# A change to a kernel

A Trainium2 kernel in raw Bass. Each change is traced through the code before it is run; then its result is given, and at the end why.

## The inputs

From the reference program:

~~~python
D_MODEL = 1024
BATCH = 1
SEQ = 512
DEPTH = 2
GRID_W = 64
CTX_LEN = 256
N_EVEN = (DEPTH + 1) // 2
N_ODD = DEPTH // 2
NORM_EPS = 1e-6
N_MOD = 6
SSD_WIDTH = D_MODEL
SSD_HEAD_DIM = 64
SSD_HEADS = SSD_WIDTH // SSD_HEAD_DIM
SSD_STATE = 128
SSD_GROUPS = 2
SSD_CONV = 3
SSD_CHUNK = 128
SSD_XBC = SSD_WIDTH + 2 * SSD_GROUPS * SSD_STATE
DT_PROJ_SCALE = 0.1
HY_WIDTH = D_MODEL
HY_SHORT = 3
HY_BANDS = 16
HY_EMB = 1 + 2 * HY_BANDS
HY_FFN = 64
HY_FAST_DECAY = 0.3
HY_SLOW_DECAY = 1.5
HY_DECAY_TARGET = 1e-2
COL_XBC = SSD_WIDTH
COL_DT = COL_XBC + SSD_XBC
COL_HY = COL_DT + 2 * SSD_HEADS
IN_COLS = COL_HY + 3 * HY_WIDTH
MIX_WIDTH = SSD_WIDTH + HY_WIDTH
ATTN_HEAD_DIM = 64
ATTN_Q_HEADS = 16
ATTN_KV_HEADS = 4
ATTN_GROUP = ATTN_Q_HEADS // ATTN_KV_HEADS
ATTN_Q_WIDTH = ATTN_Q_HEADS * ATTN_HEAD_DIM
ATTN_KV_WIDTH = ATTN_KV_HEADS * ATTN_HEAD_DIM
QKV_COLS = ATTN_Q_WIDTH + 2 * ATTN_KV_WIDTH
ATTN_SCALE = ATTN_HEAD_DIM ** -0.5
WINDOW = 128
ATTN_BLOCK = 128
~~~

The reference program's inputs, by name, type and shape:

~~~text
x: float32 [1, 512, 1024]
c: float32 [1, 1024]
ctx: float32 [1, 256, 1024]
c_ctx: float32 [1024]
ada_w: float32 [2, 1024, 6144]
ada_b: float32 [2, 6144]
norm1_g: float32 [2, 1024]
norm2_g: float32 [2, 1024]
hy_in_w: float32 [1, 1024, 5664]
ssd_conv_w: float32 [1, 3, 1536]
ssd_conv_b: float32 [1, 1536]
ssd_dt_bias: float32 [1, 2, 16]
ssd_a_log: float32 [1, 2, 16]
ssd_d: float32 [1, 16]
ssd_norm_g: float32 [1, 1024]
hy_conv_w: float32 [1, 3, 3072]
hy_conv_b: float32 [1, 3072]
hy_w1: float32 [1, 33, 64]
hy_b1: float32 [1, 64]
hy_w2: float32 [1, 64, 64]
hy_b2: float32 [1, 64]
hy_w3: float32 [1, 64, 64]
hy_b3: float32 [1, 64]
hy_w4: float32 [1, 64, 2048]
hy_freq: float32 [1, 3, 64]
hy_bias: float32 [1, 1024]
hy_out_w: float32 [1, 2048, 1024]
attn_qkv_w: float32 [1, 1024, 1536]
attn_sinks: float32 [1, 16]
attn_out_w: float32 [1, 1024, 1024]
ffn_w_in: float32 [2, 1024, 5632]
ffn_w_out: float32 [2, 2816, 1024]
final_g: float32 [1024]
~~~

## The kernel

This version passes the check below. Parts that the changes do not touch are left out, as marked.

~~~python
import concourse.bass as bass
import numpy as np
from concourse import mybir
from contextlib import ExitStack
D = 1024
LAT, CTX = 512, 256
TOK = LAT + CTX
P = 128
KT = D // P
HEADS, HD, GROUPS, STATE = 16, 64, 2, 128
XBC_BLKS = (D + 2 * GROUPS * STATE) // P
HY_FFN, HY_BANDS = 64, 16
# ... lines 13 to 15 left out
FB = FFN // P
FH = FB // 2
# ... lines 18 to 23 left out
STEPS = 2 * TOK // P
SLOTS = 3
JT = 16
HALF = JT // 2
DOWN = (6, 5)
SEGS = ((0, LAT), (LAT, TOK))
# ... lines 30 to 36 left out
VEC_W = _at
# ... lines 38 to 51 left out
    for layer in range(2):
# ... lines 53 to 55 left out
        for half in range(2):
# ... lines 57 to 59 left out
JOBS, AT = weight_jobs()
def job_blocks(kind):
    return {"ada": 0, "out0": 1, "down": 1, "v": 0}.get(kind, 2)
def plan():
    used, turn, out, last = [0, 0, 1], 0, [], None
    for kind, layer, _ in JOBS:
# ... lines 66 to 69 left out
        for u in range(n):
            pair = u if n == 2 else turn
# ... lines 72 to 79 left out
PAIR = {g: n for n, g in enumerate([g for g, job in enumerate(JOBS) if job[0] == "ada"][::2])}
G0 = AT["out0"]
SPLIT = [g for g, job in enumerate(JOBS) if job[0] != "ada"]
NTH = {g: n for n, g in enumerate(SPLIT)}
def width(g, b):
    return DOWN[b] if JOBS[g][0] == "down" else HALF
def uses(u, g):
    return sum(p == u for blocks in PLAN[:g] for p, _ in blocks) + (u == 2)
def along(values, i):
    if isinstance(i, int):
# ... lines 90 to 93 left out
class Count:
# ... lines 95 to 104 left out
    def enter(self, i, per):
        self.i, self.per, self.base = i, per, self.n
        if not isinstance(i, int):
            self.first = True
# ... lines 109 to 112 left out
def build_kernel(nc, A, out):
# ... lines 114 to 119 left out
    with ctx:
        def sb(name, shape):
            return ctx.enter_context(nc.sbuf_tensor(name, shape, f32))
# ... lines 123 to 125 left out
        Xt = sb("residual", [P, KT * TOK])
        X = Xt[:, :].rearrange("p (k t) -> p k t", k=KT)
        hn_at = -(-nc.sbuf_base // 32) * 32
        HNt = sb("normed", [P, KT * TOK])
        w_at = -(-nc.sbuf_base // 32) * 32
        W = sb("weights", [P, SLOTS, JT, P])
# ... lines 132 to 137 stand in the diff
        r_at = -(-nc.sbuf_base // 32) * 32
        R = sb("phase", [P, 29184])
        wd_at = -(-nc.sbuf_base // 32) * 32
        WD = sb("w_dt", [P, KT, 32])
        spu_at = -(-nc.sbuf_base // 32) * 32
        SPU = sb("softplus_tmp", [P, 2, 192])
        def part(name, base, at, *dims):
            return nc.alloc_sbuf_tensor_at(name, [P, *dims], f32r, offset=base + 4 * at)
        WH = part("weights_hi", r_at, 26112, 2, HALF, P)
        WL = part("weights_lo", w_at, 0, SLOTS, JT, P)
        WDH, WDL = part("w_dt_hi", spu_at, 0, KT, 32), part("w_dt_lo", wd_at, 0, KT, 32)
        HNH0 = part("normed_first_hi", x_at, 0, KT, TOK)
        YGH = part("mixed_hi", r_at, 0, 2, KT, TOK)
        YGL = [part("ssd_lo", r_at, 18432, KT, TOK), part("hyena_lo", r_at, 12288, KT, TOK)]
        HNH = part("normed_hi", r_at, 16896, KT, TOK)
        HNL = part("normed_lo", hn_at, 0, KT, TOK)
        HIDH = part("hidden_hi", r_at, 0, FH, TOK)
        HIDL = part("hidden_lo", r_at, FH * TOK, FH, TOK)
# ... lines 156 to 158 left out
        T = Tt[:, :].rearrange("p (k t) -> p k t", k=4)
# ... lines 160 to 181 left out
        G = region(12288, KT, TOK)
# ... lines 183 to 191 left out
        SSA = Tt[:, 1024:2048].rearrange("p (a c) -> p a c", a=2)
# ... lines 193 to 226 left out
        PS = ctx.enter_context(nc.psum_tensor("psum", [P, 8, 512], f32))
        PSF = PS[:, :, :].rearrange("p b c -> p (b c)")
        def pair(u):
            return PSF[:, 1024 * u:1024 * u + TOK]
# ... lines 231 to 235 left out
        def vec(name, n, w=1):
            return V[:, _cols[name] + n:_cols[name] + n + w]
# ... lines 238 to 260 left out
        (fb_ready, mlp_mm, mlp_arg, mlp_red, mlp_sin,
# ... lines 262 to 270 left out
         n_rec, n_spread, kg_rec, kg_spread, inv_ready, sq_order, wdt_in, wdt_hi, wdt_lo, row_copied, flipped, sums_ready, n_summed, hn_hi, hid_hi, hid_ready, ssq_added, mix_hi, mix_lo, at_othi, at_otlo) = (sem(n) for n in names.split())
# ... lines 272 to 289 left out
        def job_turns(eng, name, count, body, chain=None, per=0, peel=0):
            first = AT[name]
# ... lines 292 to 307 left out
        def _(sp):
            def load(gs, i, old):
                s = gs[0] % SLOTS
                for b in range(2):
                    if old == "steps":
                        sp.wait_ge(s_y, 4 * STEPS)
# ... lines 314 to 316 left out
                    sp.dma_start(W[:, s, HALF * b:HALF * b + n, :],
                                 A["wall"][along(gs, i), :, HALF * b * P:(HALF * b + n) * P].rearrange(
                                     "p (t n) -> p t n", n=P)).then_inc(w_loaded[s][b], 16)
            def run(first, end, old):
                full = (end - first) // SLOTS
                def turn(i):
                    for r in range(SLOTS):
                        load([first + n * SLOTS + r for n in range(full)], i, old)
                loops(sp, full, turn)
                for g in range(first + full * SLOTS, end):
                    load([g], 0, old)
            cuts = {0, SLOTS, G0 + 2, G0 + SLOTS, len(JOBS)}
            for g in range(1, len(JOBS)):
                if (JOBS[g][0] == "down") != (JOBS[g - 1][0] == "down"):
                    cuts.add(g)
            cuts = sorted(cuts)
            for lo, hi in zip(cuts, cuts[1:]):
                run(lo, hi, "" if lo < SLOTS else "steps" if lo == G0 + 2 else "product")
# ... lines 335 to 338 left out
        def _(pe):
            mm = pe.matmul
            def half_ready(gs, i, b):
                if JOBS[gs[0]][0] == "ada":
                    pe.wait_ge(w_loaded[gs[0] % SLOTS][b], along([16 * (g // SLOTS + 1) for g in gs], i))
                else:
                    pe.wait_ge(w_lo, along([2 * NTH[g] + b + 1 for g in gs], i))
            def pair_ready(gs, i, b):
                u = PLAN[gs[0]][b][0]
                if PLAN[gs[0]][b][1] or len(gs) > 1:
                    pe.wait_ge(pair_free[u], along([PLAN[g][b][1] for g in gs], i))
                return u
            def tiles(gs, acc, b, n, rhs, segs, first, last, by_tile=None):
# ... lines 352 to 365 stand in the diff
                    half_ready(gs, i, b)
                    u = pair_ready(gs, i, b)
                    tiles(gs, pair(u), b, KT, rhs, segs, True, True, by_tile if b == 0 else None)
                    if b == 0 and between:
                        between()
            def one_block(gs, i, rhs, segs=SEGS, by_tile=None):
                u = pair_ready(gs, i, 0)
                n0 = width(gs[0], 0)
# ... lines 374 to 380 stand in the diff
                    s = jobs[0] % SLOTS
                    for b in range(2):
                        half_ready(jobs, i, b)
                        if part == b == 0 and not (len(gs) == 1 and PAIR[gs[0]] == 0):
                            pe.wait_ge(row_copied, along([PAIR[g] for g in gs], i))
                        for k in range(2):
                            ins = mm(PS[0:2, 6, :], CS[:, 4 * part + 2 * b + k, :],
# ... lines 388 to 390 left out
            def flips(gs, i):
                if PAIR[gs[0]] == 0:
                    pe.wait_ge(c_in, 16)
                pe.wait_ge(row_copied, along([PAIR[g] + 1 for g in gs], i))
                row = ROWS[PAIR[gs[-1]] >= 8]
                for q in range(4):
                    col = along([4 * JOBS[g][2] + 2 * q + 96 * JOBS[g][1] for g in gs], i)
# ... lines 398 to 403 stand in the diff
                    pe.wait_ge(sq_ready, k + 1)
                    for a, b in segs:
                        ins = mm(NP[:, a:b], C[:, ONES, :], T[:, k % 2, a:b], start=k == 0, stop=k == KT - 1)
                    ins.then_inc(sq_mm, 1)
            def norm_sum(n, segs=SEGS):
                tiles = segs[-1][1] // P
                pe.wait_ge(sums_ready, n + 1)
                for t in range(tiles):
                    ins = mm(NS[:, 2 * t:2 * t + 2], T[:, 3, t * P:t * P + P], C[:, ONES, 0:2],
# ... lines 413 to 415 left out
                for t in range(tiles):
                    ins = mm(NP[:, t * P:t * P + P], RS[1][:, 2 * t:2 * t + 1].broadcast_to([P, P]),
# ... lines 418 to 420 left out
            early = list(range(AT["ada_a"], AT["uv"], 2))
# ... lines 422 to 430 left out
            for layer in range(3):
                if layer:
                    pe.wait_ge(mlp_sin, layer)
                for a, b in SEGS:
                    if layer == 0:
                        ins = mm(PSF[0:64, a:b], W1S[0:HY_EMB, :], ZT[0:HY_EMB, a:b], start=True, stop=True)
                    else:
                        ins = mm(PSF[0:64, a:b], WS[0:64, layer - 1, :], HF[0:64, layer - 1, a:b],
# ... lines 439 to 443 left out
            for c in range(2):
                for t in range(6):
# ... lines 446 to 450 left out
                    for j in range(2):
                        ins = mm(PS[:, 2 * (n % 2) + j, :], HF[0:64, 2, t * P:t * P + P],
# ... lines 453 to 459 left out
                for q in range(8):
                    ins = mm(PS[:, 4, 2 * q:2 * q + 2], SSA[:, q // 4, P * (q % 4):P * (q % 4) + P],
# ... lines 462 to 464 left out
                for q in range(8):
                    ins = mm(PSF[:, 2048 + P * q:2048 + P * q + P],
                             KR[1][:, 2 * q:2 * q + 1].broadcast_to([P, P]), C[:, IDENT, :], start=True, stop=True)
                ins.then_inc(kg_spread, 1)
                for f in range(6):
# ... lines 470 to 472 left out
                    for j in range(2):
# ... lines 474 to 478 left out
                        for t in ts:
                            o = (t * 512 + f * P) if lat else (2048 + (t - 4) * 256 + (f - 4) * P)
                            ins = mm(PS[:, n % 4, :], tab[:, o:o + P], SD[:, j, t, :],
# ... lines 482 to 490 left out
            def transposes_u(i, first=False):
                pe.wait_ge(u_ready, i + 1)
                if not first:
                    pe.wait_ge(tp_copied, i)
                for t in range(6):
                    ins = pe.transpose(TP[:, t * P:t * P + P], T[:, 2, t * P:t * P + P], C[:, IDENT, :])
                ins.then_inc(tp_mm, 1)
            def uv(i, gs, between=None, by_tile=None):
                def work():
                    between()
# ... lines 501 to 507 stand in the diff
            transposes_u(7)
            pe.wait_ge(tp_copied, 8)
            pe.wait_ge(t4_in, 16)
            for c in range(2):
                for f in range(6):
# ... lines 513 to 519 left out
                    for j in range(2):
                        tab = C4[:, j, :]
                        for t in ts:
                            o = (t * 512 + f * P) if lat else (2048 + (t - 4) * 256 + (f - 4) * P)
                            ins = mm(PS[:, 2 * (n % 2) + j, :], tab[:, o:o + P],
# ... lines 525 to 528 left out
            for n in range(4):
# ... lines 530 to 533 left out
                for b in range(2):
# ... lines 535 to 537 left out
                    for f in range(4):
                        for q in range(2):
                            mm(TP[:, 0:LAT], KS[:, q, f, j * P:j * P + P], C4[:, q, f * 512:f * 512 + 512],
                               start=f == 0 and q == 0, stop=f == 3 and q == 1)
                    for f in range(2):
                        for q in range(2):
                            o = 2048 + f * 256
                            ins = mm(TP[:, LAT:TOK], KS[:, q, 4 + f, j * P:j * P + P], C4[:, q, o:o + 256],
# ... lines 546 to 554 left out
            for t in range(6):
                acc = PS[:, 4, 32 * t:32 * t + 32]
# ... lines 557 to 571 left out
            for n in range(6):
# ... lines 573 to 578 left out
                if n == 2:
# ... lines 580 to 583 left out
                    mm(PS[:, 6, 192:384], C[:, ONES, :], DTS[:, 192:384], start=True, stop=True).then_inc(dec_mm, 1)
# ... lines 585 to 588 left out
            for u in range(2):
                pe.wait_ge(pair_free[u], uses(u, AT["out0"]))
# ... lines 591 to 600 left out
            def segs(s, d, b):
                pe.wait_ge(s_at, s * 4 + (b + 1))
                at_least(s_exp, s * 4 + (b - 1))
                r = b % 2
                mm(PS[:, 2 * r, :], C[:, KGTJ if d == 0 else KLTJ, :], AT2[:, r, :], start=True, stop=True)
                mm(PS[:, 2 * r + 1, :], C[:, ONES, :], AT2[:, r, :], start=True, stop=True).then_inc(s_seg, 1)
            def heads(s, d, b):
                if b == 0:
                    pe.wait_ge(s_xdt, s + 1)
# ... lines 610 to 614 left out
                for h in range(4 * b, 4 * b + 4):
                    hh = h - 4 * b
                    acc = PSF[64 * (h % 2):64 * (h % 2) + 64, 3072 + P * (h // 2):3072 + P * (h // 2) + P]
                    mm(acc, XDT[d][:, 64 * h:64 * h + 64], LEB[:, r, hh * P:hh * P + P], start=True, stop=False)
                    ins = mm(acc, HST[:, d, 64 * h:64 * h + 64], LEB[:, r, 512 + hh * P:512 + hh * P + P],
                             start=False, stop=True)
                ins.then_inc(s_y, 1)
            def states(s, d, g):
# ... lines 623 to 625 left out
                mm(PS[:, 4, :], BST[d][:, 2 + g, :], XDE[:, 512 * g:512 * g + 512], start=True, stop=True) \
                    .then_inc(s_st, 1)
            def turn(s0, chunks, last):
                for d in range(2):
                    s = s0 + d
                    more = not (last and d == 1)
                    before = (not (isinstance(s, int) and s == 0)) and not (last and d == 1)
# ... lines 633 to 644 left out
                    if more:
                        segs(s + 1, 1 - d, 1)
                    if not last:
                        states(s, d, 0)
            products_cb(0, 0, 4)
# ... lines 650 to 665 stand in the diff
                for half in range(2):
                    name = f"{layer}{half}"
# ... lines 668 to 677 stand in the diff
            def rotated(b, n):
                read([AT["qkv"] + n // 2], 0, b, pe)
                if n:
                    pe.wait_ge(q_done, n)
                mm(PS[:, 6, :], C[:, ROT, :], T[:, b, 0:LAT], start=True, stop=True).then_inc(q_rot, 1)
# ... lines 683 to 689 stand in the diff
                acc = PSF[:, 2048 + 256 * t:2048 + 256 * t + 256] if t < 4 else PS[:, 7, 256 * (t - 4):256 * (t - 3)]
                for k in range(KT):
                    wh = WH[:, k // 4, 2 * (k % 4):2 * (k % 4) + 2, :].rearrange("p a b -> p (a b)")
                    wl = WL[:, g % SLOTS, 2 * k:2 * k + 2, :].rearrange("p a b -> p (a b)")
                    h, l = HNH[:, k, t * P:t * P + P], HNL[:, k, t * P:t * P + P]
                    mm(acc, h, wh, start=k == 0, stop=False)
                    prev = mm(acc, h, wl, start=False, stop=False)
                    ins = mm(acc, l, wh, start=False, stop=k == KT - 1)
# ... lines 698 to 705 left out
            def attend(i, first):
                pe.wait_ge(at_q, i + 1)
                def scores(n):
                    b, h = divmod(n, 4)
                    lo, hi = max(b - 1, 0) * P, min(b + 2, 4) * P
                    w = hi - lo
                    c0 = 512 - w
                    r = n % 2
                    if not (first and n < 2):
# ... lines 715 to 718 left out
                    mm(S[:, c0:512], q, KG[p0:p0 + 64, lo:hi], start=True, stop=False)
                    if b > 0:
                        mm(S[:, c0:c0 + P], C[:, IDENT, :], C[:, MLEFT, :], start=False, stop=b == 3)
                    if b < 3:
                        mm(S[:, 384:512], C[:, IDENT, :], C[:, MRIGHT, :], start=False, stop=True)
                    mm(S[:, 512:768], q, KG[p0:p0 + 64, LAT:TOK], start=True, stop=True).then_inc(at_s, 1)
                def flip(n):
# ... lines 726 to 728 left out
                    if not (first and n == 0):
# ... lines 730 to 734 left out
                def values(n):
                    b, h = divmod(n, 4)
                    lo, w = max(b - 1, 0), (min(b + 2, 4) - max(b - 1, 0)) + 2
# ... lines 738 to 773 left out
        def _(act):
# ... lines 775 to 779 left out
            act.dma_start(V[:, 0:VEC_W - 2], A["vec"]).then_inc(v_in, 16)
# ... lines 781 to 795 left out
            def copy_row(gs, i):
                act.wait_ge(blocks_done, along([2 * g + 4 for g in gs], i))
                first = len(gs) == 1 and PAIR[gs[0]] == 0
                if not first:
                    act.wait_ge(flipped, along([PAIR[g] for g in gs], i))
                run(ROWS[PAIR[gs[-1]] >= 8][0:2, :], PS[0:2, 6, :], ACT.Copy).then_inc(row_copied, 1)
# ... lines 802 to 811 left out
            for c in range(2):
# ... lines 813 to 822 left out
                run(KR[0], PS[:, 4, 0:16], ACT.Sqrt, scale=0.5, bias=vec("eps", 0)).then_inc(kg_root, 1)
                act.wait_ge(kg_spread, c + 1)
                if c:
                    act.dma_start(X[:, :, :], A["xT"]).then_inc(x_in, 16)
                    act.wait_ge(kd_ev, 12)
                run(INV[:, :, :], PS[:, 4:6, :], ACT.Copy).then_inc(inv_ready, 1)
# ... lines 829 to 834 stand in the diff
            def high_parts(muls, segs=SEGS, high=HNH):
                lo, hi = segs[0][0], segs[-1][1]
                for k in range(KT):
                    act.wait_ge(n_mul, muls + k + 1)
                    run(high[:, k, lo:hi], HN[:, k, lo:hi], ACT.Copy).then_inc(hn_hi, 1)
            act.wait_ge(n_summed, 1)
            root()
            high_parts(0, high=HNH0)
            def conv_first(gs, i, b, wname, bname, blk, tbuf, wait=None):
                act.wait_ge(blocks_done, along([2 * g + 1 + b for g in gs], i))
                if wait:
                    wait()
                u = PLAN[gs[0]][b][0]
                apart()
                run(T[:, tbuf, :], pair(u), Id, scale=blk(wname), bias=blk(bname)).then_inc(cv_act, 1)
            act.wait_ge(kd_mm, 24)
            act.dma_start(C4[:, :, :], A["tab4"].rearrange("p (a b) -> p a b", a=2)).then_inc(t4_in, 16)
            def uv(gs, i, first):
                if not first:
                    copy_row([g - 2 for g in gs], i)
                for b in range(2):
                    def free():
                        if not first:
                            act.wait_ge(u_ready, i)
                    conv_first(gs, i, b, "hcw", "hcb", lambda nm: dvec(nm, (24 if nm == "hcw" else 0) + 8 + 8 * b, nm_i), b,
                               free)
                    if b == 0 and not first:
                        copy_u(i - 1)
            def copy_u(i):
                act.wait_ge(tp_mm, i + 1)
                apart()
                dst = UT[:, :, bass.ds(i, 1) if not isinstance(i, int) else slice(i, i + 1), :]
                run(dst, TP.rearrange("p (t a c) -> p t a c", t=6, a=1), ACT.Copy).then_inc(tp_copied, 1)
            firstj = AT["uv"]
            nm_i = 0
            uv([firstj], 0, True)
            with act.Fori(1, 8) as i:
                nm_i = i
                gs = [firstj + 3 * n for n in range(8)]
                uv(gs, i, False)
# ... lines 875 to 887 left out
            def z_turn(i):
                gs = [AT["z"] + 3 * n for n in range(4)]
                copy_row([g - 2 for g in gs], i)
                for b in range(2):
# ... lines 892 to 896 left out
                    run(dst, pair(b), ACT.Silu).then_inc(pair_free[b], 1)
            loops(act, 4, z_turn)
            def copy_x(blk):
# ... lines 900 to 904 left out
                run(dst, TP.rearrange("p (t c) -> p t c", t=6), ACT.Copy).then_inc(xt_copied, 1)
            def x_by_token(k):
                copy_x(k)
                if k < KT:
                    run(XBC[:, k, :], XBC[:, k, :], ACT.Copy, scale=vec("dskip", k)).then_inc(dx_ready, 1)
# ... lines 910 to 912 left out
            run(vec("alog", 0, 32), vec("alog", 0, 32), ACT.Exp).then_inc(sp_exp, 1)
            for n in range(6):
# ... lines 915 to 925 left out
                for b in range(2):
                    blk = 2 * n + b
                    read([g], 0, b, act)
                    run(XBC[:, blk, :], T[:, b, :], ACT.Silu).then_inc(xs_ready, 1)
# ... lines 930 to 936 left out
            act.wait_ge(blocks_done, 2 * G0)
            act.dma_start(X[:, :, :], A["xT"]).then_inc(x_in, 16)
            def place_b(s, d, t):
                if not (isinstance(s, int) and s < 2):
                    act.wait_ge(s_st, s * 2 - 2)
                    apart()
                run(BST[d][:, 0:2, :], XBC[:, 8:10, bass.ds(t * P, P)], ACT.Copy)
                run(BST[d][:, 2:4, :], BT[:, bass.ds(t, 1), :, :].rearrange("p a b c -> p (a b) c"),
                    ACT.Copy).then_inc(s_bst, 1)
            def turn(s0, chunks, last):
                for d in range(2):
                    s = s0 + d
                    for b in range(4):
# ... lines 950 to 952 left out
                        if not (isinstance(s, int) and s == 0 and b < 2):
                            act.wait_ge(s_y, s * 4 + (b - 1))
                        r = b % 2
                        run(LEB[:, r, :], PSF[:, 1024 * r:1024 * r + 1024], ACT.Exp).then_inc(s_exp, 1)
            act.wait_ge(xt_copied, 10)
            act.wait_ge(xs_ready, XBC_BLKS)
            place_b(0, 0, 4)
            chunk_turns(act, turn)
            for k in range(KT):
                act.wait_ge(yz_ready, k + 1)
                if k >= 2:
                    act.wait_ge(sq_mm, k - 1)
                run(T[:, k % 2, :], XBC[:, k, :], ACT.Square).then_inc(sq_ready, 1)
                if k < 4:
                    run(YGH[:, 1, k, :], G[:, k, :], ACT.Copy).then_inc(mix_hi, 1)
            act.wait_ge(sq_mm, KT)
            run(T[:, 2, :], NP, ACT.Sqrt, scale=1.0 / D, bias=vec("eps", 0)).then_inc(n_sqrt, 1)
            for k in range(4, KT):
                run(YGH[:, 1, k, :], G[:, k, :], ACT.Copy).then_inc(mix_hi, 1)
            for k in range(KT):
# ... lines 973 to 978 stand in the diff
                lo, hi = segs[0][0], segs[-1][1]
                for half in range(2):
                    name = f"up{layer}{half}"
                    done = FH * (2 * layer + half)
                    def up(gs, i, r):
                        act.wait_ge(blocks_done, along([2 * g + 1 for g in gs], i))
                        act.wait_ge(pair_free[1], along([PLAN[g][1][1] for g in gs], i))
                        run(T[:, 0, lo:hi], pair(0)[:, lo:hi], ACT.Silu).then_inc(pair_free[0], 1)
                        read(gs, i, 1, act)
                        apart()
# ... lines 989 to 994 stand in the diff
            for n in range(5):
                g = AT["qkv"] + n
                w = LAT if n < 4 else TOK
                for b in range(2):
# ... lines 999 to 1002 left out
                    run(T[:, b, 0:w], pair(b)[:, 0:w], ACT.Copy).then_inc(pair_free[b], 1)
            g = AT["qkv"] + 5
            act.wait_ge(blocks_done, 2 * g + 2)
            run(VT[:, 0:4, :], PSF[:, 2048:3072].rearrange("p (t c) -> p t c", t=4), ACT.Copy).then_inc(v_done, 1)
            act.wait_ge(blocks_done, 2 * g + 2)
            run(VT[:, 4:6, :], PS[:, 7, :].rearrange("p (t c) -> p t c", t=2), ACT.Copy).then_inc(v_done, 1)
            def attend(i, first):
                act.wait_ge(q_done, 10)
                if not first:
# ... lines 1012 to 1016 left out
                run(AST[:, 200:204], V[:, bass.ds(at, 4)], ACT.Copy).then_inc(at_group, 1)
                run(KG, KD[:, bass.ds(i, 1), :].rearrange("p a b -> p (a b)"), ACT.Copy)
                run(VG[:, :, :], VT[:, :, bass.ds(i * 64, 64)], ACT.Copy)
                src = QT[:, bass.ds(i * 2, 2), :] if not isinstance(i, int) else QT[:, 2 * i:2 * i + 2, :]
                run(QG[:, :, :], src, ACT.Copy).then_inc(at_q, 1)
                act.wait_ge(at_group, i + 1)
                def probs(n):
# ... lines 1024 to 1027 left out
                    if not (first and n < 2):
# ... lines 1029 to 1034 left out
                def out_copy(b):
                    act.wait_ge(at_ot, i * 4 + (b + 1))
                    apart()
                    run(OTH[:, bass.ds(i * 2, 2), b * P:b * P + P],
                        PS[:, 7, 0:256].rearrange("p (a c) -> p a c", a=2), ACT.Copy).then_inc(at_othi, 1)
                for n in range(16 + 3):
                    if n < 16:
                        probs(n)
                    if n >= 7 and (n - 7) % 4 == 0:
                        out_copy((n - 7) // 4)
                out_copy(3)
            attend(0, True)
# ... lines 1047 to 1052 stand in the diff
        def _(dve):
            ch = Count(dve, v_ch)
            TS, TT, STT = dve.tensor_scalar, dve.tensor_tensor, dve.scalar_tensor_tensor
            def halves(ap, n):
                return ap.rearrange("p (a c) -> p a c", a=n)
# ... lines 1058 to 1062 left out
            for layer in range(3):
                dve.wait_ge(mlp_arg, layer + 1)
                h, q = HF[0:64, layer, :], T[0:64, 0, :]
                ch.link(TS(q, h, 1.0 / (2 * float(np.pi)), MAGIC, ALU.mult, ALU.add))
                ch.link(TS(q, q, MAGIC, None, ALU.subtract))
                ch.link(STT(h, q, -TWO_PI_HI, h, ALU.mult, ALU.add))
                ch.link(STT(h, q, -TWO_PI_LO, h, ALU.mult, ALU.add))
                TS(h, h, PI_IN, -PI_IN, ALU.min, ALU.max).then_inc(mlp_red, 1)
            def mods(layer, lo, hi):
                ab = V[:, _cols["ada_b"] + 48 * layer + lo:_cols["ada_b"] + 48 * layer + hi]
                return TT(MOD[:, layer, lo:hi, :], MODP[:, layer, lo:hi, :],
                          ab.unsqueeze(2).broadcast_to([P, hi - lo, 2]), ALU.add)
            def gains(which, layer, m, name):
                g = vec(name, 8 * layer, 8).unsqueeze(2).broadcast_to([P, KT, 2])
                return STT(GA[:, which, :, :], MOD[:, layer, 8 * m:8 * m + 8, :], 1.0, g, ALU.add, ALU.mult)
            def add_squares(x, lo, hi):
                ch.link(TT(T[:, 2, lo:hi], x[:, lo:hi], x[:, lo:hi], ALU.mult))
                return TT(T[:, 3, lo:hi], T[:, 3, lo:hi], T[:, 2, lo:hi], ALU.add)
# ... lines 1081 to 1113 left out
            def norm(n, which=None, layer=0, shift=0, segs=SEGS, last=False):
                lo, hi = segs[0][0], segs[-1][1]
# ... lines 1116 to 1119 left out
                for k in range(KT):
                    ch.link(TT(HN[:, k, lo:hi], X[:, k, lo:hi], NP[:, lo:hi], ALU.mult))
                    if last:
                        TS(HN[:, k, lo:hi], HN[:, k, lo:hi], vec("fin", k), None, ALU.mult).then_inc(fin_ready, 1)
# ... lines 1124 to 1128 left out
            def split_high(gs, i, b):
# ... lines 1130 to 1132 left out
                dve.tensor_copy(WH[:, b, 0:n, :], W[:, s, HALF * b:HALF * b + n, :]).then_inc(w_hi, 1)
# ... lines 1134 to 1160 left out
            def uv(i):
                gs = [AT["uv"] + 3 * n for n in range(8)]
                for b in range(2):
                    conv(gs, i, b, "hcw", 24, lambda nm, o: dvec(nm, o + 8 + 8 * b, i), i * 2 + (b + 1))
                    next_high(gs, i, b)
# ... lines 1166 to 1237 left out
            def scale_x(s, d, t):
# ... lines 1239 to 1241 left out
                TT(XDT[d].rearrange("p (h c) -> p h c", h=HEADS), at(XTF, t).rearrange("p (h c) -> p h c", h=HEADS),
                   at(DTP, t)[:, 16 * d:16 * d + 16].unsqueeze(2).broadcast_to([P, HEADS, HD]), ALU.mult) \
                    .then_inc(s_xdt, 1)
# ... lines 1245 to 1250 left out
            def weigh(s, d, t, b):
# ... lines 1252 to 1254 left out
                dve.wait_ge(s_exp, s * 4 + (b + 1))
# ... lines 1256 to 1260 left out
            def add_y(s, t, half):
                dve.wait_ge(s_y, s * 4 + (2 * half + 2))
                xs = XBC[:, 4 * half:4 * half + 4, bass.ds(t * P, P)]
                TT(xs, xs, PS[:, 6 + half, :].rearrange("p (k c) -> p k c", k=4), ALU.add).then_inc(s_yadd, 1)
# ... lines 1265 to 1297 left out
            add_y(STEPS - 1, 0, 1)
            dve.wait_ge(s_yadd, 2 * STEPS)
            dve.wait_ge(s_bst, STEPS)
            for b in range(2):
                split_high([G0], 0, b)
            for k in range(KT):
                TT(XBC[:, k, :], XBC[:, k, :], Z[:, k, :], ALU.mult).then_inc(yz_ready, 1)
            dve.wait_ge(n_sqrt, 2)
            ch.link(dve.reciprocal(T[:, 3, :], T[:, 2, :]))
            for k in range(KT):
                STT(XBC[:, k, :], XBC[:, k, :], vec("sng", k), T[:, 3, :], ALU.mult, ALU.mult).then_inc(n_mul, 1)
            def column(layer, m, k, j):
                c = k * 1 + 8 * m if not isinstance(k, int) else k + 8 * m
                return MOD[:, layer, bass.ds(c, 1), j:j + 1].rearrange("p a b -> p (a b)")
            def res(name, layer, m, segs, squares=True):
                two = name == "out1"
                lo, hi = segs[0][0], segs[-1][1]
                if squares:
                    ch.link(dve.memset(T[:, 3, lo:hi], 0.0))
                def body(gs, i, r):
                    if not two:
                        next_high(gs, i, 0)
                    for b in range(2 if two else 1):
# ... lines 1321 to 1329 left out
                        for j, (a, e) in enumerate(segs):
                            ins = STT(x[:, a:e], pair(u)[:, a:e], column(layer, m, k, j), x[:, a:e],
                                      ALU.mult, ALU.add)
                        ins.then_inc(pair_free[u], 1)
                        if squares:
                            read(gs, i, b, dve)
                            ch.link(add_squares(x, lo, hi))
                if two:
                    for r in range(4):
                        body([AT[name] + r], 0, r)
                else:
# ... lines 1341 to 1347 stand in the diff
                for half in range(2):
                    name = f"{layer}{half}"
                    done = FH * (2 * layer + half)
                    def up(gs, i, r):
                        next_high(gs, i, 0)
                        next_high(gs, i, 1)
                        read(gs, i, 0, dve)
                        TT(T[:, 1, lo:hi], T[:, 0, lo:hi], pair(1)[:, lo:hi], ALU.mult).then_inc(pair_free[1], 1)
                        dve.wait_ge(hid_hi, r + (done + 1))
                        TT(at_row(HIDL, r)[:, lo:hi], T[:, 1, lo:hi], at_row(HIDH, r)[:, lo:hi].bitcast(f32),
                           ALU.subtract).then_inc(hid_ready, 1)
                        dve.wait_ge(hid_ready, r + (done + 1))
                    job_turns(dve, "up" + name, FH, up, peel=1)
                    res("down" + name, layer, 5, segs, squares=half == 1)
            dve.wait_ge(n_mul, 2 * KT)
            dve.wait_ge(x_in, 32)
            res("out0", 0, 2, SEGS)
            feed_forward(0, 1, SEGS)
            norm(3, 2, 1, 0)
            dve.wait_ge(rope_in, 16)
            for m in range(10):
# ... lines 1369 to 1376 left out
                TT(T[:, 2, 0:LAT], PS[:, 6, :], RC[:, 1, :], ALU.mult)
                ch.link(TT(T[:, 3, 0:LAT], T[:, b, 0:LAT], RC[:, 0, :], ALU.mult))
                dst = QT[:, m, :] if m < 8 else T[:, b, 0:LAT]
                TT(dst, T[:, 3, 0:LAT], T[:, 2, 0:LAT], ALU.add).then_inc(q_done, 1)
                dve.wait_ge(q_done, m + 1)
                if m >= 8:
                    for g in range(2):
                        for half in range(2):
                            ins = dve.tensor_copy(KD[64 * half:64 * half + 64, 2 * b + g, :],
                                                  T[64 * g:64 * g + 64, b, :])
                    ins.then_inc(k_done, 1)
            def attend(i, first):
                def row_max(n):
# ... lines 1390 to 1397 left out
                    TS(AST[:, 32 + n:33 + n], AST[:, 16 + n:17 + n], -1.0, None, ALU.mult).then_inc(at_neg, 1)
# ... lines 1399 to 1440 left out
        def _(pool):
            TT = pool.tensor_tensor
            pool.memset(vec("eps", 0), EPS).then_inc(eps_ready, 1)
            def add_ssq(c):
                for t in range(6):
                    n = 6 * c + t
                    pool.wait_ge(kg_sq, n + 1)
                    acc = SSA[:, t >= 4, :]
                    if t in (0, 4):
                        if c and t == 0:
                            pool.wait_ge(kg_ssq, 1)
                        TT(acc, SQ2[:, 0, :], SQ2[:, 1, :], ALU.add).then_inc(ssq_added, 1)
                        continue
                    pool.wait_ge(ssq_added, n)
                    TT(acc, acc, SQ2[:, 0, :], ALU.add).then_inc(g_ch, 1)
                    pool.wait_ge(g_ch, n - (c * 2 + (1 if t < 4 else 2)) + 1 - 0)
                    TT(acc, acc, SQ2[:, 1, :], ALU.add).then_inc(ssq_added, 1)
# ... lines 1458 to 1465 left out
            for k in range(KT):
# ... lines 1467 to 1469 left out
                if k:
                    TT(T[:, 3, :], T[:, 3, :], T[:, 0, :], ALU.add).then_inc(sq_order, 1)
                    pool.wait_ge(sq_order, 2 * k + 1)
            pool.memset(vec("eps", 1), EPS).then_inc(sums_ready, 1)
            def low(gs, i, halves=(0, 1)):
# ... lines 1475 to 1484 left out
            def low_parts(n, segs=SEGS, high=HNH):
                lo, hi = segs[0][0], segs[-1][1]
                for k in range(KT):
                    pool.wait_ge(hn_hi, KT * n + k + 1)
                    TT(HNL[:, k, lo:hi], HN[:, k, lo:hi], high[:, k, lo:hi].bitcast(f32), ALU.subtract) \
                        .then_inc(hn_ready, 1)
# ... lines 1491 to 1494 left out
            def product(i, first):
# ... lines 1496 to 1500 left out
                TT(T[:, 2, :], T[:, 0, :], T[:, 1, :], ALU.mult).then_inc(u_ready, 1)
# ... lines 1502 to 1527 left out
            def to_end(s, d, t):
                pool.wait_ge(s_xdt, s + 1)
# ... lines 1530 to 1549 left out
            for n in range(2 * KT):
                j, k = (1, n) if n < KT else (0, n - KT)
                src = (G if j else XBC)[:, k, :]
                pool.wait_ge(mix_hi, n + 1)
                TT(YGL[j][:, k, :], src, YGH[:, j, k, :].bitcast(f32), ALU.subtract).then_inc(mix_lo, 1)
# ... lines 1555 to 1619 left out
def _layout(a):
    def tiles(w, cols):
        return w[:, cols:cols + P].reshape(-1, P, P).transpose(1, 0, 2)
# ... lines 1623 to 1625 left out
    for g, (kind, layer, n) in enumerate(JOBS):
# ... lines 1627 to 1643 left out
        elif kind == "down":
            half, blk = n
# ... lines 1646 to 1661 left out
    vec = np.zeros((P, VEC_W - 2), np.float32)
# ... lines 1663 to 1700 left out
~~~

## The check

Each version is built for the chip and then run in the instruction-level simulator with its race detector on. The run must end, and the outputs must be finite and agree with the reference within bounds. A version can fail by a data race, a semaphore race, a deadlock, NaN or inf, wrong values, a read of memory that it has not written, or a refusal by the build. The simulator fills memory that was never written with NaN and refuses most reads of bytes that still belong to an earlier tile.

## Change 1, to the kernel above

~~~diff
--- before.py
+++ after.py
@@ -132,6 +132,7 @@
         C = sb("consts", [P, 9, P])
         V = sb("vectors", [P, VEC_W])
         MOD = sb("mods", [P, 2, 48, 2])
+        MARK = sb("mark", [P, 2])
         GA = sb("gains", [P, 4, KT, 2])
         CS = sb("silu_c", [P, KT, 2])
         Tt = sb("temps", [P, 4 * TOK])
@@ -352,14 +353,16 @@
                 s = gs[0] % SLOTS
                 for k in range(n):
                     if by_tile:
-                        by_tile(k)
+                        by_tile[0](k)
                     st, en = first and k == 0, last and k == n - 1
                     high, low = rhs(k)
                     for lo, hi in segs:
                         mm(acc[:, lo:hi], WH[:, b, k, :], high[:, lo:hi], start=st, stop=False)
-                        mm(acc[:, lo:hi], WH[:, b, k, :], low[:, lo:hi], start=False, stop=False)
+                        mm(acc[:, lo:hi], WL[:, s, HALF * b + k, :], high[:, lo:hi], start=False, stop=False)
+                    if by_tile:
+                        by_tile[1](k)
                     for lo, hi in segs:
-                        ins = mm(acc[:, lo:hi], WL[:, s, HALF * b + k, :], high[:, lo:hi], start=False, stop=en)
+                        ins = mm(acc[:, lo:hi], WH[:, b, k, :], low[:, lo:hi], start=False, stop=en)
                 ins.then_inc(blocks_done, 1)
             def two_blocks(gs, i, rhs, segs=SEGS, between=None, by_tile=None):
                 for b in range(2):
@@ -374,7 +377,7 @@
                 for b in range(2):
                     half_ready(gs, i, b)
                     tiles(gs, pair(u), b, width(gs[0], b), lambda k: rhs(n0 * b + k), segs, b == 0, b == 1,
-                          by_tile and (lambda k: by_tile(n0 * b + k)))
+                          by_tile and [lambda k, wait=wait: wait(n0 * b + k) for wait in by_tile])
             def ada(gs, i):
                 for part in range(2):
                     jobs = [g + part for g in gs]
@@ -398,6 +401,8 @@
                     dst = PS[:, 7, bass.ds(col, 2)] if not isinstance(col, int) else PS[:, 7, col:col + 2]
                     ins = mm(dst, row[0:2, q * P:q * P + P], C[0:2, IDENT, 0:2], start=True, stop=True)
                 ins.then_inc(flipped, 1)
+            def waits(high, high_base, low, low_base):
+                return [lambda k: pe.wait_ge(high, high_base + k + 1), lambda k: pe.wait_ge(low, low_base + k + 1)]
             hn = lambda k: (HNH0[:, k, :], HNL[:, k, :])
             def norm_sums(segs=SEGS):
                 for k in range(KT):
@@ -501,7 +506,7 @@
                     flips([g - 2 for g in gs], i)
                 two_blocks(gs, i, hn, between=between and work, by_tile=by_tile)
                 ada([g + 1 for g in gs], i)
-            uv(0, [AT["uv"]], by_tile=lambda k: pe.wait_ge(hn_ready, k + 1))
+            uv(0, [AT["uv"]], by_tile=waits(hn_hi, 0, hn_ready, 0))
             uv(0, [AT["uv"] + 3], lambda: transposes_u(0, True))
             with pe.Fori(0, 6) as i:
                 uv(i, [AT["uv"] + 3 * (n + 2) for n in range(6)], lambda: transposes_u(i + 1))
@@ -650,16 +655,23 @@
             segs(0, 0, 0)
             segs(0, 0, 1)
             chunk_turns(pe, turn)
-            pe.wait_ge(yz_ready, 8)
-            pe.wait_ge(s_exp, 48)
+            mixed = lambda k: ((YGH[:, 1, k, :], YGL[1][:, k, :]) if k < KT else
+                               (YGH[:, 0, k - KT, :], YGL[0][:, k - KT, :]))
+            mixed_waits = waits(mix_hi, 0, mix_lo, 0)
+            half_ready([G0], 0, 0)
+            first = pair(pair_ready([G0], 0, 0))
+            tiles([G0], first, 0, KT, mixed, SEGS, True, False, mixed_waits)
             norm_sums()
-            def res_block(name, rhs, segs=SEGS, by_tile=None):
+            half_ready([G0], 0, 1)
+            tiles([G0], first, 1, KT, lambda k: mixed(KT + k), SEGS, False, True,
+                  [lambda k, wait=wait: wait(KT + k) for wait in mixed_waits])
+            def res_block(name, rhs, segs=SEGS, by_tile=None, skip=0):
                 def body(gs, i, r):
+                    if isinstance(r, int) and r < skip:
+                        return
                     one_block(gs, i, rhs, segs, by_tile if len(gs) == 1 and isinstance(r, int) and r == 0 else None)
                 job_turns(pe, name, 8, body, peel=2 if by_tile else 0)
-            res_block("out0", lambda k: ((YGH[:, 1, k, :], YGL[1][:, k, :]) if k < KT else
-                                         (YGH[:, 0, k - KT, :], YGL[0][:, k - KT, :])),
-                      by_tile=lambda k: pe.wait_ge(mix_lo, k + 1))
+            res_block("out0", mixed, by_tile=mixed_waits, skip=1)
             parts = lambda k: (HNH[:, k, :], HNL[:, k, :])
             def feed_forward(layer, n, segs):
                 norm_sum(n, segs)
@@ -668,10 +680,11 @@
                     def up(gs, i, r):
                         ready = half == 0 and isinstance(r, int) and r == 0
                         two_blocks(gs, i, parts, segs,
-                                   by_tile=(lambda k: pe.wait_ge(hn_ready, KT * n + k + 1)) if ready else None)
+                                   by_tile=waits(hn_hi, KT * n, hn_ready, KT * n) if ready else None)
                     job_turns(pe, "up" + name, FH, up, peel=1)
-                    pe.wait_ge(hid_ready, FH * (2 * layer + half + 1))
-                    res_block("down" + name, lambda k: (HIDH[:, k, :], HIDL[:, k, :]), segs)
+                    done = FH * (2 * layer + half)
+                    res_block("down" + name, lambda k: (HIDH[:, k, :], HIDL[:, k, :]), segs,
+                              by_tile=waits(hid_hi, done, hid_ready, done))
             feed_forward(0, 1, SEGS)
             norm_sum(2)
             LS = (SEGS[0],)
@@ -683,7 +696,7 @@
             for n in range(5):
                 two_blocks([AT["qkv"] + n], 0, parts, LS if n < 4 else SEGS,
                            between=(lambda: (rotated(0, 2 * n - 2), rotated(1, 2 * n - 1))) if n else None,
-                           by_tile=(lambda k: pe.wait_ge(hn_ready, 2 * KT + k + 1)) if n == 0 else None)
+                           by_tile=waits(hn_hi, 2 * KT, hn_ready, 2 * KT) if n == 0 else None)
             g = AT["qkv"] + 5
             half_ready([g], 0, 1)
             for t in range(6):
@@ -829,6 +842,8 @@
                 while early < 8:
                     copy_row([AT["ada_a"] + 2 * early], 0)
                     early += 1
+            def sqrt_table():
+                run(MARK[:, 1:2], vec("eps", 0), ACT.Sqrt)
             def root(segs=SEGS):
                 n = 2 * segs[-1][1] // P
                 run(RS[0][:, 0:n], NS[:, 0:n], ACT.Sqrt, scale=1.0 / D, bias=vec("eps", 0)).then_inc(n_sqrt, 1)
@@ -973,6 +988,7 @@
                 act.wait_ge(n_mul, KT + k + 1)
                 run(YGH[:, 0, k, :], XBC[:, k, :], ACT.Copy).then_inc(mix_hi, 1)
             def feed_forward(layer, n, segs):
+                sqrt_table()
                 act.wait_ge(n_summed, n + 1)
                 root(segs)
                 high_parts(KT * (n + 1), segs)
@@ -989,6 +1005,7 @@
                         run(at_row(HIDH, r)[:, lo:hi], T[:, 1, lo:hi], ACT.Copy).then_inc(hid_hi, 1)
                     job_turns(act, name, FH, up, peel=1)
             feed_forward(0, 1, SEGS)
+            sqrt_table()
             act.wait_ge(n_summed, 3)
             root()
             high_parts(3 * KT)
@@ -1047,6 +1064,7 @@
             with act.Fori(1, KV) as i:
                 attend(i, False)
             feed_forward(1, 3, (SEGS[0],))
+            sqrt_table()
             act.wait_ge(n_summed, 5)
             root((SEGS[0],))
         @block.vector
@@ -1341,7 +1359,7 @@
                     peel = 2 if name == "out0" else 0
                     job_turns(dve, name, 8, body, ch, 2 * SLOTS if squares else 0, peel)
                 if squares:
-                    TS(T[:, 3, lo:hi], T[:, 3, lo:hi], 1.0, None, ALU.mult).then_inc(sums_ready, 1)
+                    dve.memset(MARK[:, 0:1], 0.0).then_inc(sums_ready, 1)
             def feed_forward(layer, n, segs):
                 norm(n + 1, 2 * layer + 1, layer, 3, segs)
                 lo, hi = segs[0][0], segs[-1][1]
~~~

### Trace

1. Hunks in order.
- `MARK` [P, 2] fp32 is a new SBUF tensor, 8 bytes per partition, before `GA`.
- `tiles` now runs WH·high and WL·high, then a second wait, then WH·low. `by_tile` becomes a pair of waits, and `one_block` wraps both.
- `waits(high, high_base, low, low_base)` is a new helper on `pe`.
- First `uv` waits on `hn_hi` and `hn_ready`.
- The out0 area drops `wait_ge(yz_ready, 8)` and `wait_ge(s_exp, 48)`. Block 0 of `G0` runs before `norm_sums()`, block 1 after it. `res_block` gains `skip`.
- The first up, down and qkv jobs use `waits`. The down jobs drop one bulk `hid_ready` wait.
- ACT gains `sqrt_table()`, writing `MARK[:, 1:2]`, at four places.
- DVE replaces the in-place `TS` on `T[:, 3]` with a memset of `MARK[:, 0:1]` that increments `sums_ready`.

2. Space. The printed tensors that matter: X, HN and W are 24576 bytes each (73728), C 4608, MOD 768, GA 256, CS 64, Tt 12288, R 116736, WD 1024, SPU 1536. That is 211008 bytes, against about 212992 usable. V's width `VEC_W` and lines 123 to 125 and 156 to 158 are left out, so the total cannot be formed. The growth is 8 bytes, or 32 with padding. Nothing printed shows an overflow.

3. `tiles` arithmetic. Does the reordered body keep the accumulation flags? The first matmul of k = 0 has `start=st`. The last of k = n-1 is WH·low with `stop=en`. The three products are the same three, on operands of the same type. Each column segment of the pair gets its start before its low product, so the sum is unchanged.

4. First `uv`. PE waits `hn_hi` k+1 and reads `HNH0[:, k]`, then waits `hn_ready` k+1 and reads `HNL[:, k]`. ACT increments `hn_hi` in `high_parts(0, high=HNH0)` once per k, and Pool increments `hn_ready` once per k. `high_parts` waits only on `n_mul`, from DVE, and on nothing that the first PE tile produces. Bases 0, KT·n and 2·KT match the pool line `wait_ge(hn_hi, KT * n + k + 1)` for the calls printed.

5. Out0, PE side. What does PE need before it reaches `norm_sums()`? `half_ready([G0], 0, 0)` waits on `w_lo`. DVE starts `split_high([G0], 0, b)` after `wait_ge(s_yadd, 2 * STEPS)`, value 24, which comes after all 48 `s_y`. So the scan's PSUM use is finished first, and DVE's `weigh` waited on `s_exp`; the removed `s_exp` 48 wait is covered for banks 0 to 3. Then `tiles([G0], first, 0, KT, mixed, SEGS, True, False, mixed_waits)` runs k = 0..7. Each k calls `wait_ge(mix_hi, k + 1)`, then `wait_ge(mix_lo, k + 1)`. The call ends only when `mix_hi` has reached 8. Only after it does `norm_sums()` issue the matmul with `ins.then_inc(sq_mm, 1)`.

6. Out0, ACT side. Who raises `mix_hi`? The printed loop is `for k in range(KT)`:
- `act.wait_ge(yz_ready, k + 1)`
- `if k >= 2: act.wait_ge(sq_mm, k - 1)`
- Square into `T[:, k % 2, :]`, incrementing `sq_ready`
- `if k < 4`: copy to `YGH[:, 1, k, :]`, incrementing `mix_hi`.

After the loop comes `act.wait_ge(sq_mm, KT)`, the `Sqrt`, and only then the copies for k = 4..7.

7. Trips by hand.
- k = 0: `yz_ready` 1, square, `sq_ready` 1, `mix_hi` 1. PE passes `mix_hi` ≥ 1. Pool writes `YGL[1][:, 0]`, `mix_lo` 1, and PE finishes tile 0.
- k = 1: `mix_hi` 2, `mix_lo` 2, PE finishes tile 1.
- k = 2: ACT stops at `wait_ge(sq_mm, 1)`. PE stops at `wait_ge(mix_hi, 3)` in tile 2.

`sq_mm` 1 comes from the k = 0 trip of `norm_sums`, which is behind PE's tile 2 in PE's stream. `mix_hi` 3 comes from the ACT copy behind ACT's wait. Neither can pass.

8. Could either count already be higher? ACT's waits `k - 1` and `KT`, and `norm_sums`'s `wait_ge(sq_ready, k + 1)`, are all based on zero. The printed code calls `norm_sums()` once. `mix_hi` is based on zero too, since Pool waits `mix_hi, n + 1` for n from 0. The k ≥ 4 copies also need `sq_mm` = 8, so even without the stop at k = 2, tile 4 would wait for the whole of `norm_sums`. The version before had `norm_sums()` ahead of any `mix_hi` or `mix_lo` wait on PE, so ACT's waits could be met. No ACT hunk moves these copies: hunk 973 adds only `sqrt_table()` after them.

9. Which streams are held? ScalarE's queue is strict FIFO, the Trainium skill's page on PSUM says, and a semaphore wait in the ACT stream lies ahead of the copy. PE's sequencer waits likewise. DVE then stops at `wait_ge(n_sqrt, 2)`, and Pool at `mix_hi` 3. SP loads depend on blocks that never complete.

10. Remaining places.
- The first down job of each half waits `hid_hi` done+k+1 and `hid_ready` done+k+1. `one_block` passes n0·b+k, so k runs 0..10, up to done+11, equal to the old bulk value for FH = 11.
- The `MARK` memset follows `ch.link(add_squares(x, lo, hi))`. The body of `Count.link` is left out. Its use before dependent operations implies a completed wait, so `T[:, 3]` would be finished when `sums_ready` rises.
- `MARK[:, 1:2]` is written only by ACT and never read. `vec("eps", 0)` is written by Pool long before. The two writers use separate columns.
- Skipping r = 0 in `res_block` matches the tiles issued by hand, with `blocks_done` incremented once per half.

11. Forecast. The certain fault, met on every schedule, is the cycle at out0: PE waits for `mix_hi` 3 before `norm_sums()`, and ACT waits for `sq_mm` 1 before raising it. No race or wrong value found above precedes it. The run should stop with a deadlock.

Verdict before the run: it deadlocks (chance of passing: 3 in 100).

### Result

The version deadlocked.

~~~text
DeadlockException: Deadlock detected!
simulate(): machine quiescent with 63 timeline(s) still parked — deadlock:
  core 0 I-11084: parked on SemWait { wait: SyncWait { sync_type: semaphore, id: 144, ant_name: Some("norm_sqrt"), wait_mode: sem_ge_imm, wait_value: Some(2), wait_reg: None }, receive_overhead_ns: 7 }
  core 0 I-13701: parked on SemWait { wait: SyncWait { sync_type: semaphore, id: 220, ant_name: Some("mixed_hi"), wait_mode: sem_ge_imm, wait_value: Some(3), wait_reg: None }, receive_overhead_ns: 35 }
[cut]
~~~

## Trying a fix

Steps 5 to 8 found it: ScalarE's square loop leaves `mixed_hi` short of 3, where an instruction is parked, and DVE's wait for `norm_sqrt` 2 follows. The message is cut. A repair must raise all eight hyena `mix_hi` counts before any `sq_mm` wait, keeping PE's early block.

~~~diff
--- before.py
+++ after.py
@@ -975,14 +975,12 @@
             chunk_turns(act, turn)
             for k in range(KT):
-                act.wait_ge(yz_ready, k + 1)
+                act.wait_ge(yz_ready, k + 1 if k < 4 else KT)
+                run(YGH[:, 1, k, :], G[:, k, :], ACT.Copy).then_inc(mix_hi, 1)
+            for k in range(KT):
                 if k >= 2:
                     act.wait_ge(sq_mm, k - 1)
                 run(T[:, k % 2, :], XBC[:, k, :], ACT.Square).then_inc(sq_ready, 1)
-                if k < 4:
-                    run(YGH[:, 1, k, :], G[:, k, :], ACT.Copy).then_inc(mix_hi, 1)
             act.wait_ge(sq_mm, KT)
             run(T[:, 2, :], NP, ACT.Sqrt, scale=1.0 / D, bias=vec("eps", 0)).then_inc(n_sqrt, 1)
-            for k in range(4, KT):
-                run(YGH[:, 1, k, :], G[:, k, :], ACT.Copy).then_inc(mix_hi, 1)
             for k in range(KT):
                 act.wait_ge(n_mul, KT + k + 1)
~~~

The first eight copies now need only `yz_ready`, which DVE raises without PE's block, so `mix_hi` and then `mix_lo` reach 8, PE enters `norm_sums()`, and the squares follow. The count stays 16. Copies 4 to 7 still follow `yz_ready` 8, which guards memory they may reuse. The remaining risk is a fault the deadlock hid: left-out Pool or PSUM ordering at `G0`, the new down waits, or the `MARK` memset. That risk is moderate. Chance of passing: 74 in 100.

The patched version passed the check.

The run confirms that the cycle is gone and that no later fault shows in the check; the patched version was not run on a chip. It cures the deadlock and keeps PE's early block, `waits` and `MARK`. It orders a little more than needed: squares 0 and 1 wait for no `sq_mm` and could stand ahead of the later copies, but now follow `yz_ready` 8. Squares 2 to 7 must follow all eight hyena copies in any case, because their `sq_mm` waits need PE's early block to be done. That copies 4 to 7 need 8 rests on left-out lines and is not proven.

## Why change 1 failed

The rule comes from the code: an increment placed behind a wait in one stream cannot help to meet that wait. Before the change, PE ran `norm_sums()` ahead of its first `mix_lo` wait at out0, so the `sq_mm` waits inside and after ACT's square loop could be met. A chip would hang too (not run), because the cycle lies in the program's own waits and each engine follows its own instruction stream.

The trace in hindsight. The forecast before the first run was right, and steps 6 and 7 decided it: their values recount. Step 1 is false in "at four places": the diff adds three `sqrt_table()` calls, one inside `feed_forward`, so they execute four times. Step 3's "the sum is unchanged" holds only up to rounding, since the order of the additions changed. Step 9's claim on SP loads, step 10's reading of `Count.link` and step 5's cover for banks 0 to 3 lean in part on left-out lines. Step 2's 211008 bytes recount, and the build got past space. The patched version keeps the tile order, `waits` and `MARK`, so the doubts of steps 3, 4 and 10 are settled for the check as a whole, though no run tested those hunks alone.

To carry over. When one engine's work is moved ahead of the step that signals another engine, list every count the moved work waits for and check that no increment it needs comes after a wait that only the delayed signal can meet, in that increment's own stream or through another engine's waits, for every trip of the loop.
